# A change to a kernel

A Trainium2 kernel in raw Bass. Each change is traced through the code before it is run; then its result is given, and at the end why.

## The inputs

From the reference program:

~~~python
D_MODEL = 1024
BATCH = 1
SEQ = 512
DEPTH = 2
DEC_BATCH = 1
DEC_SEQ = 256
PAST_LEN = 128
N_MEM = 256
EPS = 1e-6
S5_WIDTH = D_MODEL // 2
S5_GROUP = 16
S5_GROUPS = S5_WIDTH // S5_GROUP
S5_STATE = 64
GLA_HEADS = 4
GLA_DV = (D_MODEL // 2) // GLA_HEADS
GLA_DK = GLA_DV // 2
GLA_RANK = 16
GLA_TAU = 16.0
GLA_CHUNK = 64
GLA_QK = GLA_HEADS * GLA_DK
GLA_V = GLA_HEADS * GLA_DV
EV_COLS = S5_WIDTH + 2 * GLA_QK + 2 * GLA_V + 2 * GLA_RANK
EV_SPLITS = (S5_WIDTH, S5_WIDTH + GLA_QK, S5_WIDTH + 2 * GLA_QK,
             S5_WIDTH + 2 * GLA_QK + GLA_V, S5_WIDTH + 2 * GLA_QK + 2 * GLA_V)
DIFF_HEADS = 8
DIFF_DK = 64
DIFF_DV = 2 * DIFF_DK
Q_BLOCK = 128
X_HEADS = 4
X_DH = D_MODEL // X_HEADS
D_FF = 4 * D_MODEL
N_EVEN = (DEPTH + 1) // 2
N_ODD = DEPTH // 2
kernel_name = "hybrid_s5_gla_diffattn_encoder"
~~~

The reference program's inputs, by name, type and shape:

~~~text
x_prompt: float32 [1, 512, 1024]
x_sample: float32 [1, 256, 1024]
mem_prompt: float32 [1, 256, 1024]
mem_sample: float32 [1, 256, 1024]
norm_mix: float32 [2, 1024]
norm_cross: float32 [2, 1024]
norm_mem: float32 [2, 1024]
norm_mlp: float32 [2, 1024]
ev_w_in: float32 [1, 1024, 2080]
ev_w_out: float32 [1, 1024, 1024]
s5_lambda_re: float32 [1, 2, 32, 64]
s5_lambda_im: float32 [1, 2, 32, 64]
s5_log_step: float32 [1, 2, 32]
s5_b_re: float32 [1, 2, 32, 64, 16]
s5_b_im: float32 [1, 2, 32, 64, 16]
s5_c_re: float32 [1, 2, 32, 16, 64]
s5_c_im: float32 [1, 2, 32, 16, 64]
s5_d: float32 [1, 32, 16]
s5_w_glu: float32 [1, 512, 512]
gla_w_gate: float32 [1, 2, 16, 256]
gla_b_gate: float32 [1, 2, 256]
gla_norm: float32 [1, 128]
od_w_in: float32 [1, 1024, 3072]
od_w_out: float32 [1, 1024, 1024]
diff_q_norm: float32 [1, 64]
diff_k_norm: float32 [1, 64]
diff_lambda_q1: float32 [1, 64]
diff_lambda_k1: float32 [1, 64]
diff_lambda_q2: float32 [1, 64]
diff_lambda_k2: float32 [1, 64]
diff_norm: float32 [1, 128]
x_w_q: float32 [2, 1024, 1024]
x_w_kv: float32 [2, 1024, 2048]
x_w_o: float32 [2, 1024, 1024]
x_q_norm: float32 [2, 256]
x_k_norm: float32 [2, 256]
mlp_w1: float32 [2, 1024, 4096]
mlp_w2: float32 [2, 4096, 1024]
~~~

## The kernel

This version passes the check below. Parts that the changes do not touch are left out, as marked.

~~~python
import math
from collections import deque
from contextlib import ExitStack
from itertools import zip_longest
import numpy as np
import concourse.bass as bass
from concourse import mybir
F32 = mybir.dt.float32
F32R = mybir.dt.float32r
U8 = mybir.dt.uint8
ALU = mybir.AluOpType
ACT = mybir.ActivationFunctionType
AX = mybir.AxisListType
P = 128
D = 1024
KT = D // P
TP, TS = 512, 256
T = TP + TS
TT = T // P
# ... lines 20 to 25 left out
G, NS, GC = 32, 64, 16
SC = 8
NCH = T // SC
GB = 8
NB = G // GB
LAG = 2 * SC - 1
POS = SC + 2
GH, DK, DV, CH = 4, 64, 128, 64
NC12 = T // CH
# ... lines 35 to 62 left out
        self.sem = ctx.enter_context(nc.semaphore(name))
# ... lines 64 to 69 left out
class Chain:
    def __init__(self, sig):
        self.sig = sig
        self.n = 0
        self.eng = None
        self.reg = None
    def start(self, eng):
        self.eng, self.n = eng, 0
# ... lines 78 to 83 left out
    def __call__(self, ins):
        ins.then_inc(self.sig.sem, 1)
        if self.reg is None:
            self.n += 1
            self.eng.wait_ge(self.sig.sem, self.sig.base + self.n)
        else:
            self.in_loop += 1
            self.eng.wait_ge(self.sig.sem, self.reg * self.per + (self.sig.base + self.n + self.in_loop))
    def close(self):
        self.sig.base += self.n
        self.n = 0
def build(nc, params, x_in, mem_in, wt_in, wglu_in, wgate_in, bc_in, tab_in, u_dram, y_dram, k_dram, v_dram, qk_dram, vog_dram,
          lr_dram, out):
    ctx = ExitStack()
    with ctx:
        def sb(name, shape, dt=F32, on=ctx):
            return on.enter_context(nc.sbuf_tensor(name, shape, dt))
        def sig(name):
            return Signal(ctx, nc, name)
        par = sb("par", [P, NPAR])
        x = sb("x", [P, KT, T])
        gains = sb("gains", [P, 16])
        ps = ctx.enter_context(nc.psum_tensor("ps", [P, 8, 512], F32))
        def pcol(name, lo=0, n=None):
# ... lines 108 to 110 left out
        def banks(b, n=T):
            return ps[:, b:b + 2, :].rearrange("p b n -> p (b n)")[:, 0:n]
        dchain = sig("dchain")
        achain = sig("achain")
        dve_chain, act_chain = Chain(dchain), Chain(achain)
        wl_tail = [sig(f"wl{i}") for i in range(NRAW)]
        yd, lr_parked = sig("yd"), sig("lr_parked")
        wh_tail, wr_tail, td_tail = sig("wh"), sig("wr"), sig("td")
# ... lines 119 to 124 left out
        mix_h = sb("mix_h", [P, KT, T], F32R, on=over)
        mix_l = sb("mix_l", [P, KT, T], F32R, on=over)
# ... lines 127 to 129 left out
        def mixer_in():
            NHI = 3
            NT = NT_MIX
            NAT = 4
            fs = ExitStack()
            in_h, in_l = mix_h, mix_l
            mem = sb("mix_mem", [P, KT, TP], on=fs)
            ymem = sb("mix_ymem", [P, TP], on=fs)
            lr = sb("lr", [32, T], on=fs)
            ub = sb("mix_u", [P, 4, T], on=fs)
            sm = sb("s5small", [P, 25, G], on=fs)
            names = ["step", "zr", "zi", "kk", "r", "rh", "sin", "sinh", "cos", "mag", "r8", "lbr", "lbi", "nr", "den", "cr",
                     "ci", "t0", "t1", "t2", "t3", "p2r", "p2i", "p4r", "p4i"]
            S = {n: sm[:, i, :] for i, n in enumerate(names)}
            fine = sb("s5fine", [P, 2, G, 17], on=fs)
            coarse = sb("s5coarse", [P, 2, 6, G], on=fs)
            bbar = sb("bbar", [P, 2, G, GC], on=fs)
            cc = sb("cc", [P, 2, G, GC], on=fs)
            qf = sb("qf", [P, 2, POS, G], on=fs)
            qr = sb("qr", [P, 2, SC, G], on=fs)
            tabs = sb("s5tabs", [P, 2 * (SC + 1) * G + 2 * G * GC], on=fs)
            pw = tabs[:, 0:2 * (SC + 1) * G].rearrange("p (i n g) -> p i n g", i=2, g=G)
            bin_ = tabs[:, 2 * (SC + 1) * G:].rearrange("p (i g c) -> p i g c", i=2, g=G)
            spare2 = [tabs[:, T * i:T * i + T] for i in range(2)]
            dd = sb("dd", [GC, G, GC], on=fs)
            chunkmask = sb("chunkmask", [P, NCH], on=fs)
            cl = sb("cl", [P, 2, GB, POS, GC], on=fs)
            vv = sb("vv", [P, 2, GB, P], on=fs)
            rot = [sb(n, [P, GB, NCH], on=fs) for n in ("rot_re", "rot_im")]
            sq3 = sb("sq3", [P, 3, T], on=fs)
            stage = sb("stage", [P, 3, T], on=fs)
            vst = sb("vst", [P, 2, T], on=fs)
            ubf = ub[:, :, :].rearrange("p k t -> p (k t)")
# ... lines 163 to 173 stand in the diff
            pair = [sq3[:, 0, :], sq3[:, 1, :], sq3[:, 2, :], vvf[:, 0, 0:T]]
            y0 = sq3[:, 0, :]
            stf = stage[:, :, :].rearrange("p k t -> p (k t)")
            vsf = vst[:, :, :].rearrange("p k t -> p (k t)")
            square = [stage[:, 0, :], stage[:, 1, :], stage[:, 2, :], cl[:, 0].rearrange("p g n c -> p (g n c)")[:, 0:T]]
            early = [ubf[:, TP * i:TP * i + TP] for i in range(6)] + [vsf[:, TP * i:TP * i + TP] for i in range(2)]
            mbuf = [vst[:, 0, 0:TP], vst[:, 1, 0:TP], stage[:, 0, 0:TP], stage[:, 1, 0:TP]]
            par_l, bc_l = sig("m_par"), sig("m_bc")
            xl = [sig(f"m_x{i}") for i in range(4)]
            wl = [sig(f"m_w{i}") for i in range(NRAW)]
            wh, wr, td, tf = sig("m_wh"), sig("m_wr"), sig("m_td"), sig("m_tf")
# ... lines 185 to 195 stand in the diff
            def is_v(n):
                return 8 <= n < 12
            parks = list(range(4, 16))
            def n_parked(s, n):
                return 16 * sum(1 for t in parks if t < n and t % 3 == s and not is_v(t))
            def g3(a):
                return a.rearrange("p (g j) -> p g j", j=NCH)
            def bc_g(a, n):
                return a.unsqueeze(2).to_broadcast([P, a.shape[1], n])
            def tt(o, a, b, op):
                dve_chain(nc.vector.tensor_tensor(o, a, b, op))
            def ts(o, a, s1, s2, op0, op1=None):
                dve_chain(nc.vector.tensor_scalar(o, a, s1, s2, op0, op1) if op1 is not None
                          else nc.vector.tensor_scalar(o, a, s1, s2, op0))
            def cmul(dr, di, ar_, ai, br, bi, t, conj=False, done=None):
                nc.vector.tensor_tensor(t[0], ar_, br, ALU.mult)
                nc.vector.tensor_tensor(t[1], ai, bi, ALU.mult)
                nc.vector.tensor_tensor(t[2], ar_, bi, ALU.mult)
                dve_chain(nc.vector.tensor_tensor(t[3], ai, br, ALU.mult))
                nc.vector.tensor_tensor(dr, t[0], t[1], ALU.add if conj else ALU.subtract)
                if conj:
                    last = nc.vector.tensor_tensor(di, t[3], t[2], ALU.subtract)
                else:
                    last = nc.vector.tensor_tensor(di, t[3], t[2], ALU.add)
                if done is None:
                    dve_chain(last)
                else:
                    last.then_inc(done.sem, 1)
            def load_weight(eng, n):
                eng.dma_start(wraw[:, n % NRAW, :, :], wt_in[WT["ev"] + n].rearrange("p (k n) -> p k n", k=KT)).then_inc(wl[n % NRAW].sem, 16)
            def load_next(eng, n):
                if n + NRAW < NT:
                    load_weight(eng, n + NRAW)
                else:
                    m = n + NRAW - NT
                    eng.dma_start(wraw[:, n % NRAW, :, :], wt_in[WT["kv0"] + KV_ORDER[m]].rearrange("p (k n) -> p k n", k=KT))\
                        .then_inc(wl_tail[n % NRAW].sem, 16)
# ... lines 233 to 245 stand in the diff
                dst = y_dram[P * b:P * b + P].rearrange("(g c) t j -> t c g j", c=GC)
                for s in range(SC):
                    sp.dma_start(dst[s], g3(yg)[GC * s:GC * s + GC]).then_inc(yd.sem, 16)
            def park(sp, n):
                if n == NT - 1:
                    sp.wait_ge(tf.sem, 2 * NT)
                    sp.dma_start(lr_dram, lr[:, :]).then_inc(lr_parked.sem, 16)
                if n not in parks:
                    return
                if is_v(n):
                    sp.wait_ge(vcopied.sem, n - 7)
                    sp.dma_start(vog_dram[:, 0:4 * T].rearrange("p (j n) -> p j n", n=GH * DV)[:, :, (n - 8) * P:(n - 7) * P],
                                 vst[:, n % 2, :].rearrange("p (j n) -> p j n", n=P)).then_inc(v_parked[n % 2].sem, 16)
                else:
                    sp.wait_ge(tf.sem, 2 * n + 2)
                    dst = qk_dram[:, (n - 4) * T:(n - 3) * T] if n < 8 else vog_dram[:, (n - 8) * T:(n - 7) * T]
                    sp.dma_start(dst, stage[:, n % 3, :]).then_inc(parked[n % 3].sem, 16)
            def pe_tile(pe, n):
                if n < NAT:
                    pe.wait_ge(wl[n % NRAW].sem, 16 * (n // NRAW + 1))
                else:
                    pe.wait_ge(wr.sem, n - NAT + 1)
                if n == NAT:
                    pe.wait_ge(ar.sem, KT)
                m = 32 if n == NT - 1 else P
                for z, (lo, hi) in enumerate(((0, TP), (TP, T))):
                    if n >= 1:
                        pe.wait_ge(tf.sem, 2 * n - 1 + z)
                    for k in range(KT):
                        if n == 0 and z == 0:
                            pe.wait_ge(an.sem, k + 1)
                        if n < NAT:
                            last = nc.tensor.matmul(ps[:, z, 0:hi - lo], wraw[:, n % NRAW, k, :], x[:, k, lo:hi],
                                                    start=(k == 0), stop=(k == KT - 1))
                            continue
                        for j, (w_, x_) in enumerate(((whi[:, n % NHI], in_h), (whi[:, n % NHI], in_l), (wlo[:, n % NRAW], in_h))):
                            last = nc.tensor.matmul(ps[0:m, z, 0:hi - lo], w_[:, k, 0:m], x_[:, k, lo:hi],
                                                    start=(k == 0 and j == 0), stop=(k == KT - 1 and j == 2))
                    last.then_inc(td.sem, 1)
            def pe_turn_v(pe, n):
                if not is_v(n):
                    return
                pe.wait_ge(tf.sem, 2 * n + 2)
                if n > 8:
                    pe.wait_ge(vcopied.sem, n - 8)
                for j in range(TT):
                    last = nc.tensor.transpose(banks(2)[:, j * P:(j + 1) * P], stage[:, n % 3, j * P:(j + 1) * P], ident)
                last.then_inc(vtile.sem, 1)
            def pe_vt(pe, b):
                pe.wait_ge(t_v.sem, b + 1)
                for i in range(2):
                    if i == 1 and b > 0:
                        pe.wait_ge(y_copied.sem, b)
                    for g in range(GB):
                        last = nc.tensor.transpose(banks(6 - 2 * i, 1024)[:, g * P:(g + 1) * P], vv[:, i, g, :], ident)
                    last.then_inc(vt_done.sem, 1)
            def pe_lag(pe, b):
                pe.wait_ge(cl_ready.sem, b + 1)
                pe.wait_ge(vt_ready.sem, 2 * b + 2)
                for g in range(GB):
                    for z in range(2):
                        rows = slice(NS * z, NS * z + NS)
                        lo = 0 if z == 0 else 2
                        for i in range(2):
                            last = nc.tensor.matmul(banks(4 + 2 * z, 1024)[0:GC, g * P:(g + 1) * P], bbar[rows, i, GB * b + g, :],
                                                    cl[rows, i, g, lo:lo + SC, :].rearrange("p n c -> p (n c)"),
# ... lines 312 to 318 stand in the diff
                    pe.wait_ge(vt_ready.sem, 2 * b + 2)
# ... lines 320 to 334 stand in the diff
                last.then_inc(y_done.sem, 1)
            def high(a, n):
                if n < NAT or n >= NT:
                    return
                a.wait_ge(wl[n % NRAW].sem, 16 * (n // NRAW + 1))
                if n >= NAT + NHI:
                    a.wait_ge(td.sem, 2 * (n - NHI + 1))
                nc.scalar.activation(whi[:, n % NHI, :, :], wraw[:, n % NRAW, :, :], ACT.Copy).then_inc(wh.sem, 1)
            def act_tile(a, n):
                high(a, n + NHI - 1)
                for z, (lo, hi) in enumerate(((0, TP), (TP, T))):
                    a.wait_ge(td.sem, 2 * n + 1 + z)
                    src = ps[:, z, 0:hi - lo]
                    if n < 4:
                        dst, src = (ub[:, n, :].rearrange("p (s j) -> p s j", s=SC)[:, :, lo // SC:hi // SC],
                                    src.rearrange("p (j s) -> p s j", s=SC))
                    elif n == NT - 1:
                        dst, src = lr[:, lo:hi], ps[0:32, z, 0:hi - lo]
                    else:
                        dst = stage[:, n % 3, lo:hi]
                        if z == 0 and n >= 7:
                            if is_v(n - 3):
                                a.wait_ge(vtile.sem, n - 10)
                            else:
                                a.wait_ge(parked[n % 3].sem, n_parked(n % 3, n))
                    nc.scalar.activation(dst, src, ACT.Copy, scale=float(DK ** -0.5) if n in (4, 5) else 1.0).then_inc(tf.sem, 1)
                load_next(a, n)
                if n == NT - 1:
                    for i in range(4):
                        a.dma_start(mem[:, 2 * i:2 * i + 2, :], mem_in[256 * i:256 * i + 256].rearrange("(k p) t -> p k t", p=P))\
                            .then_inc(xl[i].sem, 16)
# ... lines 366 to 372 left out
            def act_vt(a, b):
                for i in range(2):
                    a.wait_ge(vt_done.sem, 2 * b + i + 1)
                    if b == 0 and i == 0:
                        a.wait_ge(ud.sem, 16 * 4)
                    nc.scalar.activation(vT[:, i, :, :].rearrange("p g c -> p (g c)"), banks(6 - 2 * i, 1024), ACT.Copy)\
                        .then_inc(vt_ready.sem, 1)
# ... lines 380 to 395 left out
            lagf = banks(4, 1024)[0:GC].rearrange("c (g n d) -> c g n d", g=GB, n=SC)
            lagb = banks(6, 1024)[0:GC].rearrange("c (g n d) -> c g n d", g=GB, n=SC)
            def act_rt(a, b):
                a.wait_ge(lag_done.sem, b + 1)
                if b > 0:
                    a.wait_ge(m_loaded.sem, 16 * SC * b)
                nc.scalar.activation(rt[:, :, SC:LAG, :], lagf[:, :, 1:SC, :], ACT.Copy)
                nc.scalar.activation(rt[:, :, 0:SC, :], lagb, ACT.Copy).then_inc(rt_copied.sem, 1)
            def act_y(a, b):
                a.wait_ge(y_done.sem, b + 1)
                if b > 0:
                    a.wait_ge(yg_ready.sem, b)
                yp = banks(4, 1024).rearrange("p (g j) -> p g j", j=P)[:, :, 0:NCH]
                nc.scalar.activation(g3(ge), yp, ACT.Square, scale=math.sqrt(0.044715))
                nc.scalar.activation(g3(ysb), yp, ACT.Copy).then_inc(y_copied.sem, 1)
            def act_tanh(a, b):
                a.wait_ge(y_e.sem, b + 1)
                nc.scalar.activation(ge, ge, ACT.Tanh, scale=math.sqrt(2.0 / math.pi)).then_inc(y_e2.sem, 1)
            def low(v, n):
                if n >= NT:
                    return
                v.wait_ge(wh.sem, n - NAT + 1)
                nc.vector.tensor_tensor(wlo[:, n % NRAW, :, :], wraw[:, n % NRAW, :, :], whi[:, n % NHI, :, :].bitcast(F32), ALU.subtract)\
                    .then_inc(wr.sem, 1)
            def dve_vv(v, b):
                spare = stf if b == 0 else ubf
                tc = [spare[:, GB * P * i:GB * P * i + GB * P] for i in range(2)]
                for h in range(2):
                    hs = slice(GB * b + 4 * h, GB * b + 4 * h + 4)
                    bb = [bbar[:, i, hs, :].unsqueeze(2).to_broadcast([P, 4, SC, GC]) for i in range(2)]
                    qq = [qr[:, i, :, hs].rearrange("p n g -> p g n").unsqueeze(3).to_broadcast([P, 4, SC, GC]) for i in range(2)]
                    ta = [t_[:, 512 * j:512 * j + 4 * P].rearrange("p (g n c) -> p g n c", g=4, n=SC) for t_ in tc for j in range(2)]
# ... lines 428 to 434 stand in the diff
                for h in halves:
                    hs = slice(GB * b + 4 * h, GB * b + 4 * h + 4)
                    cb = [cc[:, i, hs, :].unsqueeze(2).to_broadcast([P, 4, POS, GC]) for i in range(2)]
                    qb = [qf[:, i, :, hs].rearrange("p n g -> p g n").unsqueeze(3).to_broadcast([P, 4, POS, GC]) for i in range(2)]
                    o = [cl[:, i, 4 * h:4 * h + 4] for i in range(2)]
                    for i, op in ((0, ALU.add), (1, ALU.subtract)):
                        nc.vector.tensor_tensor(o[i], cb[0], qb[i], ALU.mult)
                        dve_chain(nc.vector.tensor_tensor(tmp, cb[1], qb[1 - i], ALU.mult))
                        last = nc.vector.tensor_tensor(o[i], o[i], tmp, op)
                        if h == 1 and i == 1:
                            last.then_inc(cl_ready.sem, 1)
                        else:
                            dve_chain(last)
            def dve_rot(v, b):
                gs = slice(GB * b, GB * b + GB)
                four = [t_.rearrange("p (g a c) -> p g a c", g=GB, c=16) for t_ in spare2]
                o = [t_[:, :, :].rearrange("p g (a c) -> p g a c", c=16) for t_ in rot]
                f = [fine[:, i, gs, 0:16].unsqueeze(2).to_broadcast([P, GB, 6, 16]) for i in range(2)]
                c = [coarse[:, i, :, gs].rearrange("p a g -> p g a").unsqueeze(3).to_broadcast([P, GB, 6, 16]) for i in range(2)]
                nc.vector.tensor_tensor(o[0], f[0], c[0], ALU.mult)
                nc.vector.tensor_tensor(four[0], f[1], c[1], ALU.mult)
                nc.vector.tensor_tensor(o[1], f[0], c[1], ALU.mult)
                dve_chain(nc.vector.tensor_tensor(four[1], f[1], c[0], ALU.mult))
                nc.vector.tensor_tensor(o[0], o[0], four[0], ALU.subtract)
                dve_chain(nc.vector.tensor_tensor(o[1], o[1], four[1], ALU.add))
            def dve_rt(v, b):
                v.wait_ge(rt_copied.sem, b + 1)
                dve_chain(nc.vector.tensor_tensor(rt[:, :, SC - 1, :], rt[:, :, SC - 1, :], lagf[:, :, 0, :], ALU.add))
                nc.vector.tensor_tensor(rt[:, :, SC - 1, :], rt[:, :, SC - 1, :], dd[:, GB * b:GB * b + GB, :], ALU.add)\
                    .then_inc(rt_ready.sem, 1)
            def dve_input(v, b):
                v.wait_ge(bu_done.sem, b + 1)
                bur = banks(4, 1024).rearrange("p (g j) -> p g j", j=P)[:, :, 0:NCH]
                bui = banks(6, 1024).rearrange("p (g j) -> p g j", j=P)[:, :, 0:NCH]
                er, ei = rot[0][:, :, :], rot[1][:, :, :]
                cmul(g3(z_[0]), g3(z_[1]), bur, bui, er, ei, [g3(t_) for t_ in tmpA], conj=True)
            def dve_scan(v, b):
# ... lines 472 to 476 left out
                nc.vector.tensor_tensor(g3(tmpA[0]), g3(z_[0]), er, ALU.mult)
                nc.vector.tensor_tensor(g3(tmpA[1]), g3(z_[1]), ei, ALU.mult)
                nc.vector.tensor_tensor(g3(tmpA[2]), g3(z_[0]), ei, ALU.mult)
                dve_chain(nc.vector.tensor_tensor(g3(tmpA[3]), g3(z_[1]), er, ALU.mult))
            def dve_states(v, b):
                for i, op in ((0, ALU.subtract), (1, ALU.add)):
                    o, a_, b_ = g3(z_[i]), g3(tmpA[2 * i]), g3(tmpA[2 * i + 1])
                    nc.vector.tensor_tensor(o[0:NS, :, 1:NCH], a_[0:NS, :, 0:NCH - 1], b_[0:NS, :, 0:NCH - 1], op)
                    dve_chain(nc.vector.tensor_tensor(o[NS:P, :, 0:NCH - 1], a_[NS:P, :, NCH - 2::-1], b_[NS:P, :, NCH - 2::-1], op))
                    nc.vector.memset(o[0:NS, :, 0:1], 0.0)
                    nc.vector.memset(o[NS:P, :, NCH - 1:NCH], 0.0)
                    nc.vector.memset(o[0:NS, :, TP // SC:TP // SC + 1], 0.0)
                    last = nc.vector.memset(o[NS:P, :, TP // SC - 1:TP // SC], 0.0)
# ... lines 490 to 510 left out
                    v.wait_ge(mar.sem, k - len(mbuf) + 1)
                nc.vector.scalar_tensor_tensor(mbuf[k % len(mbuf)], mem[:, k, :], pcol("mem0", k, 1), ymem[:, :], ALU.mult, ALU.mult)\
                    .then_inc(man.sem, 1)
            def dve_mem_residue(v, k):
                v.wait_ge(mah.sem, k + 1)
                nc.vector.tensor_tensor(in_lP[:, k, :], mbuf[k % len(mbuf)], in_hP[:, k, :].bitcast(F32), ALU.subtract).then_inc(mar.sem, 1)
            TILES = [(6, 7), (8, 9, 10), (11, 12, 13), (14, 15, 16)]
            with nc.Block() as block:
                @block.sync
                def _(sp):
                    sp.dma_start(par[:, :], params).then_inc(par_l.sem, 16)
                    for i in range(4):
                        sp.dma_start(x[:, 2 * i:2 * i + 2, :], x_in[256 * i:256 * i + 256].rearrange("(k p) t -> p k t", p=P))\
                            .then_inc(xl[i].sem, 16)
                    sp.dma_start(ubf[:, 0:6 * TP].rearrange("p (k t) -> p k t", t=TP), mem_in[0:6 * P].rearrange("(k p) t -> p k t", p=P))\
                        .then_inc(meml.sem, 16)
                    sp.dma_start(vsf[:, 0:2 * TP].rearrange("p (k t) -> p k t", t=TP), mem_in[6 * P:8 * P].rearrange("(k p) t -> p k t", p=P))\
                        .then_inc(meml.sem, 16)
                    load_weight(sp, 0)
                    load_weight(sp, 1)
                    sp.dma_start(bin_[:, :, :, :], bc_in[0:2].rearrange("i p (g c) -> p i g c", c=GC)).then_inc(bc_l.sem, 16)
                    sp.dma_start(cc[:, :, :, :], bc_in[2:4].rearrange("i p (g c) -> p i g c", c=GC)).then_inc(bc_l.sem, 16)
                    lo = TAB["chunkmask"][0]
                    sp.dma_start(chunkmask[:, :], tab_in[:, lo:lo + NCH]).then_inc(bc_l.sem, 16)
                    for n in range(2, NRAW):
                        load_weight(sp, n)
                    for n in range(4):
                        sp.wait_ge(tf.sem, 2 * n + 2)
                        sp.dma_start(u_dram[P * n:P * n + P].rearrange("p s j -> p (s j)"), ub[:, n, :]).then_inc(ud.sem, 16)
                    sp.wait_ge(ud.sem, 64)
                    sp.wait_ge(ar.sem, KT)
# ... lines 542 to 559 stand in the diff
                    for i in range(3):
                        sp.wait_ge(parked[i].sem, n_parked(i, NT))
                    for i in range(2):
                        sp.wait_ge(v_parked[i].sem, 32)
                    sp.wait_ge(lr_parked.sem, 16)
                @block.tensor
                def _(pe):
                    for i in range(4):
                        pe.wait_ge(acd.sem, i + 1)
                        nc.tensor.matmul(ps[:, 2, :], ones, pair[i][:, 0:512], start=(i == 0), stop=(i == 3))
                        last = nc.tensor.matmul(ps[:, 3, 0:TS], ones, pair[i][:, 512:T], start=(i == 0), stop=(i == 3))
                    last.then_inc(ssum.sem, 1)
                    for k in range(KT):
                        pe.wait_ge(msq.sem, k + 1)
                        last = nc.tensor.matmul(ps[:, 4, :], ones, early[k], start=(k == 0), stop=(k == KT - 1))
                    last.then_inc(msum.sem, 1)
                    for n in range(4):
                        pe_tile(pe, n)
                    pe_vt(pe, 0)
                    pe_tile(pe, 4)
                    pe_lag(pe, 0)
                    pe_tile(pe, 5)
                    before = [5]
                    def tile(n):
                        pe_tile(pe, n)
                        pe_turn_v(pe, before[0])
                        before[0] = n
                    pe_bu(pe, 0)
                    tile(6)
                    tile(7)
                    pe_y(pe, 0)
                    for b in range(1, NB):
# ... lines 592 to 608 left out
                def _(a):
# ... lines 610 to 631 left out
                        nc.scalar.activation(early[k], early[k], ACT.Square).then_inc(msq.sem, 1)
                    a.wait_ge(msum.sem, 1)
                    act_chain(nc.scalar.activation(ymem[:, :], ps[:, 4, :], ACT.Ln, bias=pcol("eps"), scale=1.0 / D))
                    nc.scalar.activation(ymem[:, :], ymem[:, :], ACT.Exp, scale=-0.5).then_inc(mroot.sem, 1)
                    for k in range(KT):
                        a.wait_ge(an.sem, k + 1)
                        nc.scalar.activation(in_h[:, k, :], x[:, k, :], ACT.Copy).then_inc(ah.sem, 1)
                    for n in range(4):
                        act_tile(a, n)
                    act_vt(a, 0)
                    a.wait_ge(ar.sem, KT)
                    a.wait_ge(bc_l.sem, 48)
                    act_dec(a, 0)
                    act_tile(a, 4)
                    act_rt(a, 0)
                    act_tile(a, 5)
                    before = [5]
                    def tile(n):
                        act_tile(a, n)
                        act_v(a, before[0])
                        before[0] = n
                    tile(6)
                    tile(7)
                    act_y(a, 0)
                    for b in range(1, NB):
                        t1, t2, t3 = TILES[b]
                        act_vt(a, b)
                        act_dec(a, b)
                        tile(t1)
                        act_tanh(a, b - 1)
                        tile(t2)
# ... lines 663 to 668 stand in the diff
                            for k in range(6):
                                act_mem(a, k)
                        act_y(a, b)
                    act_mem(a, 6)
                    act_mem(a, 7)
                    act_tanh(a, NB - 1)
                    nc.scalar.preload_act_table_set("natural_log_exp_and_others")
                    act_chain.close()
                @block.vector
                def _(v):
                    dve_chain.start(v)
                    v.wait_ge(par_l.sem, 16)
                    v.wait_ge(p_in.sem, 1)
                    tt(S["zr"], pcol("lre"), S["step"], ALU.mult)
                    tt(S["zi"], pcol("lim"), S["step"], ALU.mult)
                    ts(S["kk"], S["zi"], 1.0 / (2 * math.pi), MAGIC, ALU.mult, ALU.add)
                    ts(S["kk"], S["kk"], -MAGIC, None, ALU.add)
                    dve_chain(nc.vector.scalar_tensor_tensor(S["r"], S["kk"], -TWO_PI_HI, S["zi"], ALU.mult, ALU.add))
                    dve_chain(nc.vector.scalar_tensor_tensor(S["r"], S["kk"], -TWO_PI_LO, S["r"], ALU.mult, ALU.add))
                    nc.vector.tensor_scalar(S["r"], S["r"], 3.1415925, -3.1415925, ALU.min, ALU.max).then_inc(p_out.sem, 1)
                    v.wait_ge(p_in.sem, 2)
                    tmp = [S[f"t{i}"] for i in range(4)]
                    tt(S["t0"], S["sinh"], S["sinh"], ALU.mult)
                    ts(S["cos"], S["t0"], -2.0, 1.0, ALU.mult, ALU.add)
                    tt(S["lbr"], S["mag"], S["cos"], ALU.mult)
                    tt(S["lbi"], S["mag"], S["sin"], ALU.mult)
                    ts(S["nr"], S["lbr"], -1.0, None, ALU.add)
                    tt(S["t0"], pcol("lre"), pcol("lre"), ALU.mult)
                    tt(S["t1"], pcol("lim"), pcol("lim"), ALU.mult)
                    tt(S["den"], S["t0"], S["t1"], ALU.add)
# ... lines 699 to 725 left out
                    for i in range(2):
                        nc.vector.memset(qf[0:NS, i, SC + 1, :], 0.0)
                        nc.vector.memset(qf[NS:P, i, 0, :], 0.0)
                        nc.vector.tensor_copy(qf[0:NS, i, 0:SC + 1, :], pw[0:NS, i, :, :])
                        nc.vector.tensor_copy(qf[NS:P, i, 1:POS, :], pw[NS:P, i, ::-1, :])
                        nc.vector.tensor_copy(qr[NS:P, i, :, :], pw[NS:P, i, 0:SC, :])
                        last = nc.vector.tensor_copy(qr[0:NS, i, ::-1, :], pw[0:NS, i, 0:SC, :])
# ... lines 733 to 735 left out
                    t3 = [sq3[:, 1 + i // 2, (i % 2) * 384:(i % 2) * 384 + 256].rearrange("p (g c) -> p g c", c=GC) for i in range(4)]
                    for h in range(2):
                        gs = slice(16 * h, 16 * h + 16)
                        cmul(bbar[:, 0, gs, :], bbar[:, 1, gs, :], bin_[:, 0, gs, :], bin_[:, 1, gs, :],
                             bc_g(S["cr"][:, gs], GC), bc_g(S["ci"][:, gs], GC), t3)
# ... lines 741 to 745 left out
                    v.wait_ge(t_v.sem, 1)
# ... lines 747 to 766 left out
                    dve_chain(nc.vector.tensor_tensor(dd[:, :, :], pcol("s5d")[0:GC].unsqueeze(2).to_broadcast([GC, G, GC]),
                                                      ident[0:GC, 0:GC].unsqueeze(1).to_broadcast([GC, G, GC]), ALU.mult))
# ... lines 769 to 781 left out
                    for b in range(1, NB):
# ... lines 783 to 804 left out
                    dve_gelu(v, NB - 1)
                    dve_gelu_end(v, NB - 1)
# ... lines 807 to 811 left out
        def trunk_tail(mem, ymem):
# ... lines 813 to 829 left out
            in_h = {"P": in_hP, "S": sb("in_hS", [P, KT, TS], F32R, on=fl)}
            in_l = {"P": in_lP, "S": sb("in_lS", [P, KT, TS], F32R, on=fl)}
# ... lines 832 to 866 left out
            lr = dist[0:32, 0:T]
# ... lines 868 to 876 left out
            tf = [sig(f"tf{i}") for i in range(2)]
            gs = {g: {n: sig(f"{n}_{g}") for n in ("sqd", "acd", "ssum", "sroot", "snew", "an", "ah", "ar", "ap", "hx",
                                                   "qad", "tqd", "vtr", "vcp", "kvl", "kad", "ksc")} for g in "PS"}
            gs["F"] = {n: sig(f"{n}_F") for n in ("sqd", "ssum", "sroot", "snew", "an")}
            sc_done, neg, expd, prob, tr, trc, outd, ofree = (sig(f"att_{n}") for n in (
                "sc", "neg", "exp", "prob", "tr", "trc", "out", "ofree"))
            lam_a, disl = sig("lam_a"), sig("disl")
            stored = sig("stored")
            lrl, yl, mkl = sig("lrl"), sig("yl"), sig("mkl")
            qkl, ogl, xl = ({g: sig(f"{n}_{g}") for g in "PS"} for n in ("qkl", "ogl", "xl"))
            glud, glx, gle, gld = sig("glud"), sig("glx"), sig("gle"), sig("gld")
            zd, ein, eout, din, dout, krd, qrd, ktd, ktr, scd, scr, kvd, wrd, ood, oor, fsig = (sig(f"gla_{n}") for n in (
                "zd", "ein", "eout", "din", "dout", "krd", "qrd", "ktd", "ktr", "scd", "scr", "kvd", "wrd", "ood", "oor", "fsig"))
            kout, vout = ([sig(f"{n}{i}") for i in range(2)] for n in ("kout", "vout"))
# ... lines 891 to 899 left out
            class Norm:
                def __init__(self, g, gain, src=None, root=None, stat=True):
                    z = gs[g]
                    self.g, self.gain, self.src = g, gain, x[:, :, cols(g)] if src is None else src
# ... lines 904 to 954 left out
            class Gla:
# ... lines 956 to 966 left out
                def src(self, k):
# ... lines 968 to 977 left out
            class Memory:
                def __init__(self, layer, ready):
# ... lines 980 to 983 left out
                    self.vtr, self.vcp = z["vtr"].take(KT), z["vcp"].take(KT)
# ... lines 985 to 989 left out
            class Product:
                def __init__(self, kind, g, w0, ready, n=KT, rhs=None, norm=None, up=None, layer=0):
# ... lines 992 to 1001 left out
                    if kind == "qkv":
# ... lines 1003 to 1007 left out
                        self.vtr, self.vcp = z["vtr"].take(KT), z["vcp"].take(KT)
# ... lines 1009 to 1025 left out
            def norm_steps(nm, cuts):
                r = [[("nstat", nm), ("napply", nm, 0, cuts[0])]]
                for j, hi in enumerate(cuts):
                    r.append([("nfin", nm, cuts[j - 1] if j else 0, hi)])
                    if hi < KT:
                        r[-1].append(("napply", nm, hi, cuts[j + 1]))
# ... lines 1032 to 1213 left out
            def load_kv(eng, g, layer):
                for i in range(2):
                    eng.wait_ge(kout[i].sem, (layer + 1) * 32 * XH // 2)
                    eng.wait_ge(vout[i].sem, (layer + 1) * 32 * KT // 2)
                eng.dma_start(km[g], k_dram[layer, GI[g]].rearrange("p (k m) -> p k m", k=KT)).then_inc(gs[g]["kvl"].sem, 16)
                eng.dma_start(vm[g], v_dram[layer, GI[g]].rearrange("p (j d) -> p j d", j=2)).then_inc(gs[g]["kvl"].sem, 16)
# ... lines 1220 to 1247 left out
            def pe_post(pe, t):
# ... lines 1249 to 1265 left out
                if prod.kind == "mem" and i >= KT:
# ... lines 1267 to 1270 left out
                    last.then_inc(z["vtr"].sem, 1)
# ... lines 1272 to 1276 left out
                if prod.kind == "qkv" and i >= 16:
# ... lines 1278 to 1282 left out
                    last.then_inc(z["vtr"].sem, 1)
# ... lines 1284 to 1388 left out
            def act_square(a, nm, i, src):
# ... lines 1390 to 1392 left out
                nc.scalar.activation(ring[nm.g][:, i % 2, :], src, ACT.Square).then_inc(z["sqd"].sem, 1)
            def act_tile(a, t):
# ... lines 1395 to 1401 left out
                elif prod.kind == "mem":
                    h, j = i % KT // 2, i % 2
                    a.wait_ge(td.sem, m + 1)
                    if i < KT:
                        if h >= 1:
                            a.wait_ge(z["vtr"].sem, prod.vtr + 2 * h - 1 + j)
# ... lines 1408 to 1423 left out
                elif prod.kind == "qkv":
# ... lines 1425 to 1427 left out
                    if i >= 18:
                        a.wait_ge(z["vtr"].sem, prod.vtr + i - 17)
# ... lines 1430 to 1446 left out
            def act_fin(a, nm, lo, hi):
# ... lines 1448 to 1450 left out
                for k in range(lo, hi):
# ... lines 1452 to 1537 left out
            def dve_post(v, t):
# ... lines 1539 to 1550 left out
                if prod.kind == "mem" and i >= KT:
                    v.wait_ge(z["vtr"].sem, prod.vtr + i - KT + 1)
# ... lines 1553 to 1563 left out
                if prod.kind == "qkv" and i >= 16:
                    v.wait_ge(z["vtr"].sem, prod.vtr + i - 15)
                    nc.vector.tensor_copy(dv[g][:, :, (i - 16) * P:(i - 15) * P], ps[:, 5, 0:N[g]].rearrange("p (b n) -> p b n", n=P))\
                        .then_inc(z["vcp"].sem, 1)
            def dve_apply(v, nm, lo, hi):
                g, z = nm.g, gs[nm.g]
                for k in range(lo, hi):
                    if k >= 2:
                        v.wait_ge(z["ar"].sem, nm.ar + k - 1)
                    nc.vector.scalar_tensor_tensor(ring[g][:, k % 2, :], nm.src[:, k, :], pcol(nm.gain, k, 1), nm.root[:, :],
                                                   ALU.mult, ALU.mult).then_inc(z["an"].sem, 1)
            def dve_fin(v, nm, lo, hi):
                g, z = nm.g, gs[nm.g]
                for k in range(lo, hi):
# ... lines 1578 to 1599 left out
            def dve_cross_out(v, a, t):
                g = a.g
                if 0 <= t - 2 < a.n:
# ... lines 1603 to 1606 left out
                    src = ps[:, 7, :].rearrange("p (j n) -> p j n", j=2)
                    to = slice(half * 256, half * 256 + 256)
                    dve_chain(nc.vector.tensor_copy(in_h[g][:, 2 * h:2 * h + 2, to], src))
                    nc.vector.tensor_tensor(in_l[g][:, 2 * h:2 * h + 2, to], src, in_h[g][:, 2 * h:2 * h + 2, to].bitcast(F32),
# ... lines 1611 to 1673 left out
            def act_glu(a, o, k):
# ... lines 1675 to 1682 left out
                nc.scalar.activation(e_[:, TP:T], ps[:, b + 1, 0:TS], ACT.Exp, scale=-0.5).then_inc(glx.sem, 1)
# ... lines 1684 to 1906 left out
            def act_split(a, gl_, lo, hi):
                z = gs[gl_.g]
                for k in range(lo, hi):
# ... lines 1910 to 1915 left out
                    nc.scalar.activation(in_h[gl_.g][:, k, :], gl_.src(k), ACT.Copy).then_inc(z["ah"].sem, 1)
            def dve_split(v, gl_, lo, hi):
                z = gs[gl_.g]
                for k in range(lo, hi):
                    v.wait_ge(z["ah"].sem, gl_.ah + k + 1)
                    nc.vector.tensor_tensor(in_l[gl_.g][:, k, :], gl_.src(k), in_h[gl_.g][:, k, :].bitcast(F32), ALU.subtract)\
                        .then_inc(z["ar"].sem, 1)
            def load_gates(a, g, n):
                a.wait_ge(ood.sem, n)
                a.dma_start(og[g], vog_dram[:, 4 * T:8 * T].rearrange("p (h t) -> p h t", h=GH)[:, :, cols(g)]).then_inc(ogl[g].sem, 16)
# ... lines 1926 to 1934 left out
            with nc.Block() as block:
                @block.sync
                def _(sp):
                    sp.dma_start(lr, lr_dram).then_inc(lrl.sem, 16)
                    sp.wait_ge(yd.sem, 16 * SC * NB)
# ... lines 1940 to 1942 left out
                    def load_qkv(g):
                        sp.dma_start(qk[g], qk_dram.rearrange("p (k t) -> p k t", k=4)[:, :, cols(g)]).then_inc(qkl[g].sem, 16)
                        sp.dma_start(vtok[g], vog_dram[:, 0:4 * T].rearrange("p (j n) -> p j n", n=GH * DV)
# ... lines 1946 to 2038 left out
                                    a.wait_ge(gs["P"]["ar"].sem, gl["P"].ar + KT)
# ... lines 2040 to 2106 left out
def kernel(**inputs):
# ... lines 2108 to 2112 left out
    def cols(v):
        return v.reshape(-1, P).T
# ... lines 2115 to 2122 left out
    for name, src in (("dq", "diff_q_norm"), ("dk", "diff_k_norm")):
        put(name, _np.concatenate([w[src][0], w[src][0]])[:, None])
# ... lines 2125 to 2131 left out
    put("lstep", _np.repeat(w["s5_log_step"][0], NS, axis=0))
    put("s5d", w["s5_d"][0].T)
    put("eps", _np.full((P, 1), EPS, _np.float32))
    put("one", _np.ones((P, 1), _np.float32))
    mask = _np.ones((P, NCH), _np.float32)
    mask[:NS, [0, TP // SC]] = 0
    mask[NS:, [0, TS // SC]] = 0
# ... lines 2139 to 2142 left out
    b_ri = [w[n][0].transpose(0, 2, 1, 3).reshape(P, G * GC) for n in ("s5_b_re", "s5_b_im")]
    c_ri = [w[n][0].transpose(0, 3, 1, 2).reshape(P, G * GC) for n in ("s5_c_re", "s5_c_im")]
# ... lines 2145 to 2164 left out
    arrays = {
        "params": par,
        "x_in": _np.concatenate([w["x_prompt"][0], w["x_sample"][0]], 0).T,
        "mem_in": _np.concatenate([w["mem_prompt"][0], w["mem_sample"][0]], 0).T,
# ... lines 2169 to 2177 left out
    scratch = [nc.dram_tensor(n, (512, SC, NCH), F32, kind="Internal").ap() for n in ("u_scratch", "y_scratch")]
    scratch += [nc.dram_tensor(n, (DEPTH, 2, P, 2048), F32, kind="Internal").ap() for n in ("k_scratch", "v_scratch")]
    scratch += [nc.dram_tensor(n, (P, w_ * T), F32, kind="Internal").ap() for n, w_ in (("qk_scratch", 4), ("vog_scratch", 8))]
    scratch.append(nc.dram_tensor("lr_scratch", (32, T), F32, kind="Internal").ap())
    out = nc.dram_tensor("y_out", (D, T), F32, kind="ExternalOutput").ap()
    build(nc, *args, *scratch, out)
    r = _run(nc, [arrays], core_ids=[0])
    y = r.results[0]["y_out"].T
    return (y[None, :TP], y[None, TP:])
~~~

## The check

Each version is built for the chip and then run in the instruction-level simulator with its race detector on. The run must end, and the outputs must be finite and agree with the reference within bounds. A version can fail by a data race, a semaphore race, a deadlock, NaN or inf, wrong values, a read of memory that it has not written, or a refusal by the build. The simulator fills memory that was never written with NaN and refuses most reads of bytes that still belong to an earlier tile. The race detector takes semaphore waits and drains, with what follows from them, as order. Queue order serves between TensorE's matmuls and transposes, except in the row-tile case below; on another engine it does not order a compute instruction's write after an earlier compute instruction's read, whatever the distance. It also counts as data races, when nothing orders them, two engines on one PSUM bank and 32-partition quadrant, reads included; two matmuls from different row tiles of one tiling mode into one bank and quadrant; and two Pool instructions in which different Q7 cores both read or both write the same 16 partitions, the cores being counted from each operand's start partition. A wait on an engine's compute instruction covers its earlier compute instructions. Most reads of SBUF or PSUM bytes last written under another tensor's name are refused, padding included.

## Change 1, to the kernel above

~~~diff
--- before.py
+++ after.py
@@ -163,11 +163,11 @@
             vT = ubf[:, 0:2 * GB * P].rearrange("p (i g c) -> p i g c", i=2, g=GB)
             mt = ubf[:, 2 * GB * P:3 * GB * P].rearrange("p (g c) -> p g c", g=GB)
             xf = x[:, :, :].rearrange("p k t -> p (k t)")
-            u2 = x[:, 0, :].rearrange("p (g j) -> p g j", j=NCH)
             dec = x[:, 1, :]
             z_ = [x[:, 2, :], x[:, 3, :]]
             rt = xf[0:GC, 4 * T:4 * T + GB * LAG * GC].rearrange("p (g n c) -> p g n c", g=GB, n=LAG)
             free_words = xf[:, 4 * T + GB * LAG * GC:8 * T]
+            u2 = [w.rearrange("p (g j) -> p g j", j=NCH) for w in (x[:, 0, :], free_words[:, 0:T])]
             vvf = vv[:, :, :, :].rearrange("p i g c -> p i (g c)")
             tmpA = [spare2[0], vvf[:, 0, 0:T], vvf[:, 1, 0:T], spare2[1]]
             ysb, ge, yg = sq3[:, 0, :], sq3[:, 1, :], sq3[:, 2, :]
@@ -185,11 +185,12 @@
             p_in, p_out = sig("m_pin"), sig("m_pout")
             sqd, acd, ssum, sroot, an, ah, ar = (sig(f"m_{n}") for n in ("sqd", "acd", "ssum", "sroot", "an", "ah", "ar"))
             dec_ready = sig("m_dec")
-            ud, ul, t_v, vt_done, vt_ready, cl_ready, lag_done, rt_copied, rt_ready, m_loaded = (sig(f"m_{n}") for n in (
-                "ud", "ul", "tv", "vtd", "vtr", "cl", "lag", "rtc", "rtr", "ml"))
+            ud, t_v, vt_done, vt_ready, cl_ready, lag_done, rt_copied, rt_ready, m_loaded = (sig(f"m_{n}") for n in (
+                "ud", "tv", "vtd", "vtr", "cl", "lag", "rtc", "rtr", "ml"))
             bu_done, st_ready, y_done, y_copied, y_e, y_e2, yg_ready = (sig(f"m_{n}") for n in (
                 "bu", "st", "yd", "yc", "ye", "ye2", "ygr"))
             vtile, vcopied = sig("m_vt"), sig("m_vc")
+            ul = [sig(f"m_ul{i}") for i in range(2)]
             meml, msq, msum, mroot, man, mah, mar = (sig(f"m_mem{n}") for n in ("l", "sq", "sum", "root", "an", "ah", "ar"))
             parked = [sig(f"m_park{i}") for i in range(3)]
             v_parked = [sig(f"m_vpark{i}") for i in range(2)]
@@ -233,13 +234,13 @@
             def load_u(sp, b):
                 src = u_dram[P * b:P * b + P].rearrange("(g c) s j -> s c g j", c=GC)
                 for s in range(SC):
-                    sp.dma_start(u2[GC * s:GC * s + GC], src[s]).then_inc(ul.sem, 16)
-            def load_mt(sp, b):
-                sp.wait_ge(rt_ready.sem, b + 1)
+                    sp.dma_start(u2[b % 2][GC * s:GC * s + GC], src[s]).then_inc(ul[b % 2].sem, 16)
+            def load_mt(eng, b, lo=0, hi=SC):
+                eng.wait_ge(rt_ready.sem, b + 1)
                 if b > 0:
-                    sp.wait_ge(y_done.sem, b)
-                for s in range(SC):
-                    sp.dma_start(mt[GC * s:GC * s + GC, :, :], rt[:, :, SC - 1 - s:2 * SC - 1 - s, :].rearrange("c g t d -> c g (t d)"))\
+                    eng.wait_ge(y_done.sem, b)
+                for s in range(lo, hi):
+                    eng.dma_start(mt[GC * s:GC * s + GC, :, :], rt[:, :, SC - 1 - s:2 * SC - 1 - s, :].rearrange("c g t d -> c g (t d)"))\
                         .then_inc(m_loaded.sem, 16)
             def store_y(sp, b):
                 sp.wait_ge(yg_ready.sem, b + 1)
@@ -312,7 +313,7 @@
                                                     start=(i == 0), stop=(i == 1))
                 last.then_inc(lag_done.sem, 1)
             def pe_bu(pe, b):
-                pe.wait_ge(ul.sem, 16 * SC * (b + 1))
+                pe.wait_ge(ul[b % 2].sem, 16 * SC * (b // 2 + 1))
                 if b == 0:
                     pe.wait_ge(rt_ready.sem, 1)
                 else:
@@ -320,15 +321,15 @@
                 for i in range(2):
                     for g in range(GB):
                         o = banks(4 + 2 * i, 1024)[:, g * P:g * P + NCH]
-                        nc.tensor.matmul(o[0:NS], vT[:, i, g, 0:NS], u2[:, g, :], start=True, stop=True)
-                        last = nc.tensor.matmul(o[NS:P], vT[:, i, g, NS:P], u2[:, g, ::-1], start=True, stop=True)
+                        nc.tensor.matmul(o[0:NS], vT[:, i, g, 0:NS], u2[b % 2][:, g, :], start=True, stop=True)
+                        last = nc.tensor.matmul(o[NS:P], vT[:, i, g, NS:P], u2[b % 2][:, g, ::-1], start=True, stop=True)
                 last.then_inc(bu_done.sem, 1)
             def pe_y(pe, b):
                 pe.wait_ge(m_loaded.sem, 16 * SC * (b + 1))
                 pe.wait_ge(st_ready.sem, b + 1)
                 for g in range(GB):
                     o = banks(4, 1024)[:, g * P:g * P + NCH]
-                    nc.tensor.matmul(o, mt[:, g, :], u2[:, g, :], start=True, stop=False)
+                    nc.tensor.matmul(o, mt[:, g, :], u2[b % 2][:, g, :], start=True, stop=False)
                     for i in range(2):
                         last = nc.tensor.matmul(o, cl[:, i, g, 1:SC + 1, :].rearrange("p n c -> p (n c)"),
                                                 g3(z_[i])[:, g, :], start=False, stop=(i == 1))
@@ -428,7 +429,7 @@
                     o = [vv[:, i, 4 * h:4 * h + 4, :].rearrange("p g (n c) -> p g n c", n=SC) for i in range(2)]
                     cmul(o[0], o[1], bb[0], bb[1], qq[0], qq[1], ta, done=t_v if h else None)
             def dve_cl(v, b, halves=(0, 1)):
-                spare = stf if b == 0 else free_words
+                spare = stf if b == 0 else tmpA[0]
                 tmp = spare[:, 0:4 * POS * GC].rearrange("p (g n c) -> p g n c", g=4, n=POS)
                 if b > 0:
                     v.wait_ge(y_done.sem, b)
@@ -542,18 +543,20 @@
                     load_u(sp, 0)
                     park(sp, 4)
                     load_mt(sp, 0)
+                    load_u(sp, 1)
                     park(sp, 5)
                     park(sp, 6)
                     park(sp, 7)
                     for b in range(1, NB):
-                        sp.wait_ge(y_done.sem, b)
-                        load_u(sp, b)
                         if b > 1:
                             park(sp, TILES[b - 1][2])
                         store_y(sp, b - 1)
                         t1, t2, t3 = TILES[b]
                         park(sp, t1)
-                        load_mt(sp, b)
+                        load_mt(sp, b, 0, SC // 2)
+                        if b + 1 < NB:
+                            sp.wait_ge(y_done.sem, b)
+                            load_u(sp, b + 1)
                         park(sp, t2)
                     park(sp, NT - 1)
                     store_y(sp, NB - 1)
@@ -663,6 +666,7 @@
                         act_rt(a, b)
                         if b == NB - 1:
                             high_tail(a, 0)
+                        load_mt(a, b, SC // 2, SC)
                         tile(t3)
                         if b == NB - 1:
                             high_tail(a, 1)
~~~

### Trace

1. The hunks, in order.
- Names: `u2` becomes a list, `x[:, 0, :]` and `free_words[:, 0:T]`.
- Semaphores: `ul` leaves the single-signal tuple and becomes two signals, `ul[0]` and `ul[1]`.
- `load_u` writes `u2[b % 2]` and increments `ul[b % 2]`. `load_mt` takes an engine and a range of `s`.
- `pe_bu` waits `ul[b % 2]` for `16 * SC * (b // 2 + 1)`. `pe_bu` and `pe_y` read `u2[b % 2]`.
- `dve_cl` for b > 0 takes its scratch from `tmpA[0]`, not `free_words`.
- Sync queue: `load_u(sp, 1)` comes early, load b+1 sits inside trip b after `y_done`, and `load_mt` covers only s = 0..3 for b ≥ 1.
- Scalar queue: `load_mt(a, b, SC // 2, SC)` goes between `act_rt` and `tile(t3)`.

2. Shapes. T = 768, GB = 8, LAG = 15, GC = 16. `rt` covers words 3072 to 3072 + 1920 = 4992 of `xf`, on partitions 0..15. `free_words` is 4992..6144, that is 1152 words, and `u2[1]` takes 4992..5760. It is disjoint from `rt`, from `z_` (1536..3072) and from `dec` (768..1536). The view is 8 groups of 96 = 768. A row slice of 16 partitions matches `src[s]` of 16 × 8 × 96. The matmul moving operand is 96 fp32 words, forward or reversed, as it was in `u2`. No SBUF is added. One semaphore is added. The operands are legal.

3. Can `load_u(sp, 1)` overwrite live `x`? It follows `sp.wait_ge(ar.sem, KT)` and four waits of `tf` up to 8. The count `ar` = 8 follows the copies and residues of `x`. The count `tf` = 8 follows the tensor engine's tiles 0..3, which are the matmuls that read `x[:, k, lo:hi]`. The source `u_dram` rows 128..255 were stored before `sp.wait_ge(ud.sem, 64)`. Both sides are ordered. The old reader and writer of `free_words` was `dve_cl` at b ≥ 1, and the diff moves it away.

4. Counts of `ul`. Each load adds 8 × 16 = 128.
- b = 0: `ul[0]` reaches 128, and the wait is 128.
- b = 1: `ul[1]` reaches 128, and the wait is 16·8·(0+1) = 128.
- b = 2: `ul[0]` reaches 256, and the wait is 256.
- b = 3: `ul[1]` reaches 256, and the wait is 256.

Could load 2 help meet the wait of b = 0? It is issued after `y_done` ≥ 1, which comes from `pe_y(0)`, itself behind `pe_bu(0)` and its wait. Load 3 likewise follows `y_done` ≥ 2. No wait can be met by a mixture of loads.

5. Reuse of the two buffers. Load 2 writes `u2[0]`, last read by `pe_y(0)`; `sp.wait_ge(y_done.sem, b)` at b = 1 closes it. Load 3 writes `u2[1]`, last read by `pe_y(1)`; the same line at b = 2 closes it. At b = 3, `b + 1 < NB` is false and nothing is loaded. `pe_y(b)` reads the buffer that `pe_bu(b)` waited for earlier on the same queue.

6. `m_loaded`, now fed from two queues. For b = 0 the defaults give 8 DMAs on sync: 128. For b ≥ 1 sync issues s = 0..3 and scalar s = 4..7, 64 each, so the total is again 128(b + 1). The Trainium skill (DMA page) warns that DMAs sharing a semaphore can fill each other's count; only the whole sum proves landing. `pe_y(b)` waits for 128(b + 1), which is the sum of everything issued by then. Can block b + 1 add early? Both halves of b + 1 wait for `y_done` ≥ b + 1, whose producer waited for 128(b + 1). It cannot.

7. Data of the scalar half. It reads `rt` after `rt_ready` ≥ b + 1; that increment is on the vector engine's last add, behind `rt_copied` and a chained add. It writes `mt` on partitions 64..127 after `y_done` ≥ b, so `pe_y(b-1)` has finished reading. `act_rt(b+1)` overwrites `rt` only after `m_loaded` ≥ 128(b + 1), which includes both halves. `mt` is words 2048..3072 of `ubf`; `vT` and the scratch of `dve_vv` take 0..2048. This closes.

8. Can the scalar queue hang at the new wait? `y_done` ≥ b was already waited for by `act_y(b-1)`. `rt_ready` needs `dve_rt(b)`. `act_rt(b)` has passed `lag_done`, hence `cl_ready` ≥ b + 1, so the vector queue has already passed `dve_cl(b)`. What might it still need from scalar before `dve_rt(b)`? `act_tanh(b-1)` is before. `high(a, n + NHI - 1)` in `act_tile(t2)` has issued weight t2 + 2 = t3 + 1, so `low` up to t3 + 1 can proceed. A `low` of t3 + 2, or a memory step waiting for `act_mem`, would close a cycle, but the vector loop body is left out. No printed line puts one there.

9. Sync order. In trip b: for b > 1 the park of the preceding trip's t3, then `store_y(b-1)`, park of t1, half of `load_mt(b)`, wait `y_done` ≥ b, load b + 1, park of t2. The wait repeats one already met inside `load_mt`. `pe_bu(b)` needs a load issued in the preceding trip or the prologue, so it never needs a later line of this trip. No cycle comes from the move.

10. `tmpA[0]` as scratch. It is `spare2[0]`, 768 words; `tmp` needs 4·10·16 = 640. Does the write follow earlier reads? `dve_input` ends its `cmul` with `dve_chain(last)`, which covers the reads of `t[0]`. `dve_rot` also ends chained. Inside `dve_cl` each pass is chained before the next write of `tmp`.

11. The last pass, h = 1 and i = 1, increments only `cl_ready`, with no chain, and it reads `tmp`. Would the next writer of `tmpA[0]` race? The vector queue's order alone does not protect a write after a read. For b > 0 `pe_bu` waits only for `ul[b % 2]` and `vt_ready`, and `pe_lag(b)` overwrites banks 4..7 after `cl_ready`. That fits `dve_input(b)` before `dve_cl(b)`, so the immediate unchained write in `cmul` would not follow. If `dve_scan` follows, its products read the scanned `z_`, so a wait on the scans would come before the `tmpA[0]` write. Its lines 472 to 476 are left out.

12. A second question on `tmpA[0]`: `dve_scan` fills `tmpA[0..3]` and `dve_states` reads them. A `dve_cl(b)` between the two would destroy the product and give wrong values. The calls stand in left-out lines 783 to 804, so this stays open. The printed lines show `cl_ready` is needed early, for `pe_lag`, `act_rt`, `dve_rt` and `load_mt`, which favours a place before the scan.

13. Weighing. The counts, both `u2` buffers, the `mt` halves and the queue waits all close. The riskiest new access is the `tmpA[0]` scratch: entry is closed by `dve_chain(last)` in `cmul`, while exit depends on the unseen vector order. The next risk is the early write of `u2[1]`, closed by the `ar` and `tf` waits. No printed line leads to a fault, so the expectation is a pass, with wrong values or a race through `tmpA[0]` as the main alternative.

Verdict before the run: it passes the check (chance of passing: 77 in 100).

### Result

The version passed the check. It also gave the right result on a Trainium2 chip.

## Why change 1 passed

A near version failed with a semaphore race:

~~~text
SemaphoreRace: SP (I-96) increments semaphore 138:m_ul from 128 to 144 and is not ordered after PE (I-473)'s wait for it >= 128, which can be met by SP (I-77) (incremented it to 16), SP (I-78) (incremented it to 32), SP (I-79) (incremented it to 48), SP (I-80) (incremented it to 64), SP (I-81) (incremented it to 80), SP (I-82) (incremented it to 96), SP (I-83) (incremented it to 112), SP (I-84) (incremented it to 128) and also by SP (I-78) (incremented it to 32), SP (I-79) (incremented it to 48), SP (I-80) (incremented it to 64), SP (I-81) (incremented it to 80), SP (I-82) (incremented it to 96), SP (I-83) (incremented it to 112), SP (I-84) (incremented it to 128) and this update: on hardwar [cut]
~~~

From that version to this one:

~~~diff
--- before.py
+++ after.py
@@ -186,9 +186,10 @@
             sqd, acd, ssum, sroot, an, ah, ar = (sig(f"m_{n}") for n in ("sqd", "acd", "ssum", "sroot", "an", "ah", "ar"))
             dec_ready = sig("m_dec")
-            ud, ul, t_v, vt_done, vt_ready, cl_ready, lag_done, rt_copied, rt_ready, m_loaded = (sig(f"m_{n}") for n in (
-                "ud", "ul", "tv", "vtd", "vtr", "cl", "lag", "rtc", "rtr", "ml"))
+            ud, t_v, vt_done, vt_ready, cl_ready, lag_done, rt_copied, rt_ready, m_loaded = (sig(f"m_{n}") for n in (
+                "ud", "tv", "vtd", "vtr", "cl", "lag", "rtc", "rtr", "ml"))
             bu_done, st_ready, y_done, y_copied, y_e, y_e2, yg_ready = (sig(f"m_{n}") for n in (
                 "bu", "st", "yd", "yc", "ye", "ye2", "ygr"))
             vtile, vcopied = sig("m_vt"), sig("m_vc")
+            ul = [sig(f"m_ul{i}") for i in range(2)]
             meml, msq, msum, mroot, man, mah, mar = (sig(f"m_mem{n}") for n in ("l", "sq", "sum", "root", "an", "ah", "ar"))
             parked = [sig(f"m_park{i}") for i in range(3)]
@@ -234,5 +235,5 @@
                 src = u_dram[P * b:P * b + P].rearrange("(g c) s j -> s c g j", c=GC)
                 for s in range(SC):
-                    sp.dma_start(u2[b % 2][GC * s:GC * s + GC], src[s]).then_inc(ul.sem, 16)
+                    sp.dma_start(u2[b % 2][GC * s:GC * s + GC], src[s]).then_inc(ul[b % 2].sem, 16)
             def load_mt(eng, b, lo=0, hi=SC):
                 eng.wait_ge(rt_ready.sem, b + 1)
@@ -313,5 +314,5 @@
                 last.then_inc(lag_done.sem, 1)
             def pe_bu(pe, b):
-                pe.wait_ge(ul.sem, 16 * SC * (b + 1))
+                pe.wait_ge(ul[b % 2].sem, 16 * SC * (b // 2 + 1))
                 if b == 0:
                     pe.wait_ge(rt_ready.sem, 1)
~~~

The change issues `load_u(sp, 1)` in the prologue, where no line orders it after the tensor engine's `pe_bu(0)` or after the increments of load 0. Two loads can then be in flight at once. Each load is 8 DMAs of 16, so it adds 128.

The near version kept one `ul` with `wait_ge(ul.sem, 16 * SC * (b + 1))`. The message shows it: SP I-77 to I-84 raise `m_ul` to 128, and I-96, likely the first DMA of load 1, takes it from 128 to 144 while PE I-473's wait for 128 may still be open. Part of load 1 could then stand in for a missing part of load 0. The DMA page of the Trainium skill states the same rule: one semaphore per in-flight slot.

Here `.then_inc(ul[b % 2].sem, 16)` separates the two. `ul[0]` gets load 0, then load 2, and load 2 is issued only after `sp.wait_ge(y_done.sem, b)` at b = 1. That count comes from `pe_y(0)`, behind `pe_bu(0)` on the tensor queue. `ul[1]` has loads 1 and 3, the latter after `y_done` ≥ 2. The waits 128, 128, 256, 256 match `16 * SC * (b // 2 + 1)`.

The kernel before the change could use one semaphore because `sp.wait_ge(y_done.sem, b)` stood before every `load_u(sp, b)` with b ≥ 1.

The trace in hindsight. Step 4 decided it: it recounted both signals and showed that loads 2 and 3 follow the waits they could disturb. It did not spell out load 1 against the wait of b = 0, which is the near version's fault; the separate `ul[1]` in its own table closes that pair. Step 6 made the same test for `m_loaded`, now fed from two queues.



Steps 8, 11 and 12 rested on left-out lines: the order of the vector queue, and where `dve_cl(b)` stands relative to the scan. The simulator pass settles for this version that the scalar queue does not hang and that `tmpA[0]` is neither raced on nor spoiled. The separate chip run gave the right result.

To carry over. When a DMA load is prefetched into a second buffer, check whether its increments are ordered after the wait for the previous load, or after the increments which that wait counts. If they are ordered after neither, and the wait takes less than the sum of the loads in flight, either order the later load or give each buffer its own semaphore, with the wait counts recounted per buffer.
